# A change to a kernel

A Trainium2 kernel in raw Bass. Each change is traced through the code before it is run; then its result is given, and at the end why.

## The inputs

From the reference program:

~~~python
D_MODEL = 1024
BATCH = 1
SEQ = 256
DEPTH = 1
DEC_BATCH = 8
DEC_SEQ = 8
PAST_LEN = 2048
PAGE_SIZE = 128
HEAD_DIM = 64
MIX_WIDTH = D_MODEL
CONV_CH = MIX_WIDTH // 4
CONV_K = 31
NSA_HEADS = MIX_WIDTH // 2 // HEAD_DIM
NSA_KV_HEADS = max(1, NSA_HEADS // 4)
GQA_GROUP = NSA_HEADS // NSA_KV_HEADS
CMP_BLOCK = 64
SEL_BLOCK = 64
N_SEL = 16
WINDOW = 512
Q_BLOCK = 64
FORCE_SCORE = 1e4
RET_HEADS = MIX_WIDTH // 4 // HEAD_DIM
RET_CHUNK = 128
N_EXPERTS = 32
TOP_K = 4
D_FF = D_MODEL
SWIGLU_LIMIT = 7.0
SWIGLU_ALPHA = 1.702
MOE_BLOCK = 128
PLE_DIM = 256
DEEPNORM_ALPHA = (2 * DEPTH) ** 0.25
DEEPNORM_BETA = (8 * DEPTH) ** -0.25
LN_EPS = 1e-5
NEG_INF = -1e30
TINY = 1e-30
COL_CONV = 2 * CONV_CH
COL_Q = NSA_HEADS * HEAD_DIM
COL_KV = 6 * NSA_KV_HEADS * HEAD_DIM
COL_GATE = 3 * NSA_HEADS
COL_RET = 4 * RET_HEADS * HEAD_DIM
IN_COLS = COL_CONV + COL_Q + COL_KV + COL_GATE + COL_RET
kernel_name = 'hybrid_conv_nsa_retention_moe_decoder_step'
~~~

The reference program's inputs, by name, type and shape:

~~~text
x_prompt: float32 [1, 256, 1024]
x_sample: float32 [8, 8, 1024]
p_prompt: float32 [1, 1, 256, 256]
p_sample: float32 [1, 8, 8, 256]
cache_nsa_kv: float32 [1, 160, 128, 4, 2, 64]
cache_win_kv: float32 [1, 8, 512, 2, 2, 64]
state_ret: float32 [1, 8, 4, 64, 64]
state_conv: float32 [1, 8, 30, 256]
page_table: int32 [8, 16]
w_in: float32 [1, 1024, 2840]
w_out: float32 [1, 1024, 1024]
conv_w: float32 [1, 31, 256]
conv_b: float32 [1, 256]
conv_ln_g: float32 [1, 256]
conv_ln_b: float32 [1, 256]
ret_norm_g: float32 [1, 256]
ln1_g: float32 [1, 1024]
ln1_b: float32 [1, 1024]
w_router: float32 [1, 1024, 32]
b_router: float32 [1, 32]
w_up: float32 [1, 32, 1024, 2048]
b_up: float32 [1, 32, 2048]
w_down: float32 [1, 32, 1024, 1024]
b_down: float32 [1, 32, 1024]
w_ple: float32 [1, 256, 1024]
w_plg: float32 [1, 1024, 1024]
ln2_g: float32 [1, 1024]
ln2_b: float32 [1, 1024]
~~~

## The kernel

This version passes the check below. Parts that the changes do not touch are left out, as marked.

~~~python
import math
F = 4
D, NPR, NB, TS = 1024, 256, 8, 8
NSM = NB * TS
NT = NPR + NSM
KT = D // 128
HD, HEADS, KV, GQ = 64, 8, 2, 4
PAST, PAGE = 2048, 128
NPG = PAST // PAGE
WIN = 512
RH, CC, CK = 4, 256, 31
NE, TOPK, FF, PLE = 32, 4, 1024, 256
CAP = 128
# ... lines 14 to 16 left out
LIMIT, SALPHA = 7.0, 1.702
MT = [128, 128, 64]
# ... lines 19 to 33 left out
def constants():
# ... lines 35 to 55 left out
    ds = q[None, :] - q[:, None]
# ... lines 57 to 122 left out
def build(nc, A, O):
# ... lines 124 to 128 left out
    MUL, ADD, SUB, MAXOP = ALU.mult, ALU.add, ALU.subtract, ALU.max
    JOB = jobs()
    LAY, NCONST, NLATE, LATE = const_layout()
    TE, VE, SE, GE = nc.tensor, nc.vector, nc.scalar, nc.gpsimd
    ctx = ExitStack()
    with ctx:
        def sem(name):
            return ctx.enter_context(nc.semaphore(name))
# ... lines 137 to 146 left out
        y_split = ctx.enter_context(nc.sbuf_tensor("y_split", [128, YCOLS], f32r))
        arena = ctx.enter_context(nc.sbuf_tensor("arena", [128, SIZE], f32))
        page_ids = ctx.enter_context(nc.sbuf_tensor("page_ids", [1, NB * NPG], i32))
        items_i = ctx.enter_context(nc.sbuf_tensor("items_i", [1, 1], i32))
        top_i = ctx.enter_context(nc.sbuf_tensor("top_i", [128, 3, 8], u32))
        conv_w = ctx.enter_context(nc.sbuf_tensor("conv_w", [128, 2, CK + 1], f32))
        psum = ctx.enter_context(nc.psum_tensor("psum", [128, 8, 512], f32))
# ... lines 154 to 221 left out
        S, Qbd, Vnew = su.take(2688), su.take(NB, 64), su.take(128)
# ... lines 223 to 234 left out
        NI = ROUNDS * NE
        rank_all, gate_all = ec.take(3, NI + 8), ec.take(3, NI + 8)
# ... lines 237 to 240 left out
        slot_no, slot_fold, turner, turn_fold, few = ec.take(CAP), ec.take(CAP), ec.take(128), ec.take(128), ec.take(NI + 8)
        P, PG, PGT = ec.take(3, CAP), ec.take(3, CAP), ec.take(384)
        hu, gate_col = ec.take(2 * FF), ec.take(1)
        ln2 = split(hu, (2, D))
        gg, uu = ec.take(8, CAP), ec.take(8, CAP)
        act_sb = Cut(U0 + 6 * D, C0).take(8, CAP)
# ... lines 247 to 253 left out
        y_hi, y_lo = y_split[:, 0:D], y_split[:, D:2 * D]
        PT01 = y_split[:, 2 * D:].rearrange("p (m n) -> p m n", m=3)
# ... lines 256 to 276 left out
        ylo_ready, PT_ready = sem("ylo_ready"), sem("PT_ready")
        xlo_ready, act_hi_ready, act_lo_ready = sem("xlo_ready"), sem("act_hi_ready"), sem("act_lo_ready")
        P_ready, gathered, xg_ready = sem("P_ready"), sem("gathered"), sem("xg_ready")
        up_done, hu_ready, PG_turned, PGT_ready = sem("up_done"), sem("hu_ready"), sem("PG_turned"), sem("PGT_ready")
        hu_turned, g_ready, e_ready, act_ready = sem("hu_turned"), sem("g_ready"), sem("e_ready"), sem("act_ready")
        y_stored, var_ready, std_ready = sem("y_stored"), sem("var_ready"), sem("std_ready")
        y_ready, scattered, added, y_out = sem("y_ready"), sem("scattered"), sem("added"), sem("y_out")
# ... lines 284 to 309 left out
        def _(sp):
# ... lines 311 to 314 left out
            def page_loads(b, dst, part, here):
                with sp.Fori(0, NPG // 4) as k:
                    sp.load(page_regs, page_ids[0:1, bass.ds(k * 4 + b * NPG, 4)])
                    pages = [page_value(reg) for reg in page_regs]
                    for n, page in enumerate(pages):
                        sp.dma_start(dst[:, bass.ds(k * 1024 + n * 256, 256)],
                                     A["pages"][bass.ds(page, 1), :, part * 256:part * 256 + 256].rearrange("a p n -> (a p) n")).then_inc(here, 16)
# ... lines 322 to 386 left out
            n_items = sp.value_load(items_i[0:1, 0:1], min_val=NE, max_val=NI)
# ... lines 388 to 392 left out
            sp.wait_ge(hu_turned, n_items * 2)
            sp.dma_start(ln2, A["ln"][:, 2:4]).then_inc(ln2_in, 16)
        @block.tensor
        def _(pe):
            def mm(out, lhsT, rhs, start, stop):
                return TE.matmul(out, lhsT, rhs, start=start, stop=stop, skip_group_check=True)
# ... lines 399 to 405 left out
            for j in range(NTILE):
# ... lines 407 to 409 left out
                for k in range(KT):
                    last = mm(ps(job)[:, 0:NT], w_in[:, j % 4, k], xT[:, k], k == 0, k == KT - 1)
# ... lines 412 to 426 left out
            for p in range(4):
                last = mm(ps(("gates",))[:, 24 * p:24 * p + 24], const("pick", 4, 128)[0:64, p], gsig[0:64, 2], True, True)
# ... lines 429 to 431 left out
            half = [slice(b2 * 64, b2 * 64 + 64) for b2 in range(2)]
            def sample_cmp(p):
                job = ("sc", p)
                open_bank(pe, job)
                for b2 in range(2):
                    last = mm(ps(job)[half[b2], 0:32], Qbd[:, 2 * p + b2], cm[:, 2 * p + b2, 0], True, True)
# ... lines 438 to 444 left out
            def sample_importance(p):
# ... lines 446 to 448 left out
                close(mm(ps(job)[:, 0:32], const("headsum"), pcm, True, True), job)
            def sample_scores(p):
                for c in range(6):
                    job = ("sw", p, c)
                    open_bank(pe, job)
                    for b2 in range(2):
                        b = 2 * p + b2
                        pe.wait_ge(sel_here[b % 4], 16 * 17 * (b // 4 + 1))
                        if c == 0:
                            last = mm(ps(job)[half[b2], :], Qbd[:, b], win[:, b % 4, 0], True, True)
                        elif c == 1:
                            mm(ps(job)[half[b2], 0:64], Qbd[:, b], uT[:, TWK, NPR:NT], True, True)
                            last = mm(ps(job)[half[b2], 64:128], Qbd[:, b], uT[:, TSK, NPR:NT], True, True)
                        else:
                            q = 4 * (c - 2)
                            last = mm(ps(job)[half[b2], :], Qbd[:, b], sel_slot[b % 4][:, q:q + 4, 0], True, True)
                    close(last, job)
            def sample_output(p, b2):
                job, cols, b = ("o", p), half[b2], 2 * p + b2
                out = ps(job)[:, cols]
                mm(out, vcr[0:32, b2], PT[0:32, 21, cols], True, False)
                for t in range(21):
                    v = (win[:, b % 4, 1, t * 128:t * 128 + 128] if t < 4 else
                         Vnew if t == 4 else sel_slot[b % 4][:, t - 5, 1])
                    last = mm(out, v, PT[:, t, cols], False, t == 20)
# ... lines 474 to 509 left out
            def prompt_scores(qi, hh):
                i, g = hh % 4, hh // 4
                gp = slice(g * 64, g * 64 + 64)
# ... lines 513 to 516 left out
                mm(ps(job)[:, 0:Kq], q, uT[gp, TSK, 0:Kq], True, True)
                close(mm(ps(job)[:, 256:256 + Kq], q, uT[gp, TWK, 0:Kq], True, True), job)
            for qi in range(2):
                for g in range(2):
                    job = ("pc", qi, g)
                    open_bank(pe, job)
                    gp = slice(g * 64, g * 64 + 64)
                    for i in range(4):
                        last = mm(ps(job)[:, 4 * i:4 * i + 4], uT[gp, TQ + i, qi * 128:qi * 128 + 128], cmp_p[gp, 0], True, True)
# ... lines 526 to 548 left out
            def prompt_output(n):
# ... lines 550 to 552 left out
                for g in range(2):
                    m = 2 * n + g
                    gp = slice(g * 64, g * 64 + 64)
                    freed(pe, ("ppt", qi, i + 4 * g))
                    out = ps(job)[gp, 0:128]
                    mm(out, vcp[0:4, gp], pcT[0:4, 8 * qi + i + 4 * g], True, False)
                    for b2 in range(2):
                        for k in range(qi + 1):
                            last = mm(out, kvR[:, k, 3 + 2 * b2, gp], PTp[:, m % 4, b2 * (qi + 1) + k], False,
# ... lines 562 to 575 left out
            def head(hh):
                return slice((hh % 2) * 64, (hh % 2) * 64 + 64)
            for c in range(3):
                M = MT[c]
                for z in range(2):
                    job = ("att", c, z)
                    open_bank(pe, job)
                    for hh in (z, z + 2):
                        last = mm(ps(job)[0:M, hh * 128:hh * 128 + M], uT[head(hh), TRK + hh // 2, tok(c)],
# ... lines 585 to 592 left out
                for z in range(2):
# ... lines 594 to 596 left out
                    for hh in (z, z + 2):
                        out = ps(job)[0:M, hh * 64:hh * 64 + 64]
                        last = mm(out, attT[0:M, hh, 0:M], rvR[0:M, c, hh * 64:hh * 64 + 64], True, c != 1)
                        if c == 1:
                            last = mm(out, q_dec[head(hh), hh // 2], S1[head(hh), hh // 2], False, True)
                    close(last, job)
                if c < 2:
# ... lines 604 to 606 left out
                    for hh in range(RH):
                        last = mm(ps(job)[head(hh), (hh // 2) * 64:(hh // 2) * 64 + 64], kd[:, hh * 64:hh * 64 + 64],
                                  rvR[:, c, hh * 64:hh * 64 + 64], True, True)
                    close(last, job)
            for z in range(2):
                job = ("ri", z)
                open_bank(pe, job)
                for hh in (z, z + 2):
                    for b in range(NB):
                        last = mm(ps(job)[0:64, hh * 64:hh * 64 + 64], q_wide[head(hh), hh // 2, b],
                                  s_in[head(hh), hh // 2, b], b == 0, b == NB - 1)
                close(last, job)
            for hp in range(2):
                job = ("rS_s", hp)
                open_bank(pe, job)
                for hh in (2 * hp, 2 * hp + 1):
                    last = mm(ps(job)[head(hh), :], kd[0:64, hh * 64:hh * 64 + 64], v_wide[0:64, hh], True, True)
# ... lines 624 to 645 left out
            for m in range(3):
                freed(pe, ("mx", m))
                for c in range(2):
                    job = ("wo", m, c)
                    open_bank(pe, job)
                    for k in range(KT):
                        last = mm(ps(job)[0:MT[m], :], mixT[:, k, tok(m)], w_out[:, k, c * 512:c * 512 + 512], k == 0, k == KT - 1)
# ... lines 653 to 663 left out
            for m in range(3):
# ... lines 665 to 668 left out
                for k in range(KT):
                    last = mm(ps(job)[0:MT[m], 0:NE], hT[:, k, tok(m)], wr[:, k], k == 0, k == KT - 1)
# ... lines 671 to 673 left out
            for m in range(3):
                for c in range(2):
                    for what, w, x, K in (("plg", w_plg, hT, KT), ("ple", w_ple, pT, 2)):
                        job = (what, m, c)
                        open_bank(pe, job)
                        for k in range(K):
                            last = mm(ps(job)[0:MT[m], :], x[:, k, tok(m)], w[:, k, c * 512:c * 512 + 512], k == 0, k == K - 1)
                        close(last, job)
            pe.wait_ge(mask_ready, 3)
            for m in range(3):
                job = ("rank", m)
                open_bank(pe, job)
                for j in range(m + 1):
                    w = const("lower") if j == m else ones
                    last = mm(ps(job)[0:MT[m], 0:NE], w[0:MT[j], 0:MT[m]], Mk[0:MT[j], j], j == 0, j == m)
# ... lines 689 to 691 left out
            for j in range(3):
                last = mm(ps(job)[:, 0:NE], ones[0:MT[j], :], Mk[0:MT[j], j], j == 0, j == 2)
# ... lines 694 to 698 left out
            close(last, job)
            freed(pe, ("GT",))
            for m in range(3):
                for c in range(2):
                    job = ("bd", m, c)
                    open_bank(pe, job)
                    close(mm(ps(job)[0:MT[m], :], GTs[0:NE, tok(m)], bdn[0:NE, c * 512:c * 512 + 512], True, True), job)
            for job in list(JOB)[-8:]:
                freed(pe, job)
            def gather(i1):
                pe.wait_ge(P_ready, i1)
                for k in range(KT):
                    for m in range(3):
# ... lines 712 to 729 stand in the diff
                for k in range(KT):
                    pe.wait_ge(hi_ready, i * 12 + (k + 1))
                    for n_pass, (x, w) in enumerate(passes):
                        for n in range(4):
                            if w is w_lo and n == 0:
                                pe.wait_ge(lo_ready, i * 12 + (k + 7))
                            if w is w_lo and n == DVE_COLS // 512:
                                pe.wait_ge(lo_ready2, i * 12 + (k + 7))
                            final = k == KT - 1 and n_pass == len(passes) - 1
                            last = mm(psum[0:CAP, n, :], x[:, k], w[:, k % 3, n * 512:n * 512 + 512], k == 0 and n_pass == 0, final)
                            if final and n < 3:
                                last.then_inc(up_done, 1)
                    last.then_inc(chunk_used, 1)
            def down_product(i, passes):
                pe.wait_ge(PGT_ready, i + 1)
                pe.wait_ge(PT_ready, i + 2)
                for q in range(4):
# ... lines 747 to 751 left out
                    for n_pass, (x, w) in enumerate(passes):
                        for a, c in ((0, 0), (0, 1), (1, 0), (1, 1)):
# ... lines 754 to 758 left out
                            last = mm(psum[0:CAP, 4 + c, :], x[:, 2 * q + a], w[:, ch % 3, at:at + 512],
                                      q == 0 and n_pass == 0 and a == 0, q == 3 and n_pass == len(passes) - 1 and a == 1)
                    last.then_inc(chunk_used, 1)
            gather(1)
            n_ready = items_ready
            pe.wait_ge(n_ready, 1)
            n_items = pe.value_load(items_i[0:1, 0:1], min_val=NE, max_val=NI)
            with pe.Fori(0, ROUNDS) as r:
                with pe.If(n_items > r * NE):
                    with pe.Fori(0, NE) as e:
                        i = r * NE + e
                        many_slots = pe.value_load(many_i[0:1, bass.ds(i, 1)], min_val=0, max_val=1)
                        with pe.If(many_slots > 0):
# ... lines 772 to 797 stand in the diff
            def root(n, v):
                act.wait_ge(var_ready, n + 1)
                SE.activation(v, v, ACT.Sqrt).then_inc(std_ready, 1)
            def take(job, *pairs):
                full(act, job)
                for dst, src in pairs:
                    last = SE.activation(dst, src, ACT.Copy)
                last.then_inc(bank_free[bank(job)], 1)
            def tile_load(j):
                act.dma_start(w_in[:, j % 4], A["w_in"][j]).then_inc(w_in_here[j % 4], 16)
            act.dma_start(xT, A["xT"]).then_inc(x_in, 16)
            for j in range(4):
                tile_load(j)
# ... lines 811 to 814 left out
            for j in range(NTILE):
                full(act, ("proj", j))
                scale = 0.125 if j in (TQ, TQ + 1, TQ + 2, TQ + 3, TRK, TRK + 1) else 1.0
                SE.activation(uT[:, j], ps(("proj", j))[:, 0:NT], ACT.Copy, scale=scale).then_inc(bank_free[bank(("proj", j))], 1)
# ... lines 819 to 822 left out
            SE.activation(uT[:, TG:TG + 2], uT[:, TG:TG + 2], ACT.Sigmoid).then_inc(conv_e, 1)
            for m in range(3):
# ... lines 825 to 829 left out
                SE.activation(gsig[0:M, m], gateR[0:M, m], ACT.Sigmoid).then_inc(gsig_ready, 1)
# ... lines 831 to 836 left out
            def exp_s(p, n):
                a, b = ((0, 576), (576, 2688))[n]
                act.wait_ge(s_max, 2 * p + n + 1)
                SE.activation(S[:, a:b], S[:, a:b], ACT.Exp, bias=nmx[:, n + 1:n + 2],
                              accum_out=sums[:, n + 1:n + 2]).then_inc(s_exp, 1)
            def scale_s(p, n):
                a, b = ((0, 576), (576, 2688))[n]
                act.wait_ge(s_fac, 2 * p + n + 1)
                SE.activation(S[:, a:b], S[:, a:b], ACT.Copy, scale=fac[:, n + 1:n + 2]).then_inc(s_scaled, 1)
            for p in range(4):
                exp_s(p, 0)
                act.wait_ge(cmp_max, p + 1)
                SE.activation(st, st, ACT.Exp, bias=nmx[:, 0:1], accum_out=sums[:, 0:1]).then_inc(cmp_exp, 1)
# ... lines 850 to 860 left out
            SE.activation(pcs, pcs, ACT.Exp).then_inc(pc_exp, 1)
            def soften(m):
                Kq = 128 * (m // 8 + 1)
                for b2 in range(2):
                    act.wait_ge(p_max, 2 * m + b2 + 1)
                    SE.activation(Sp[:, m % 4, b2, 0:Kq], Sp[:, m % 4, b2, 0:Kq], ACT.Exp, bias=nmxp[:, m % 4, b2:b2 + 1],
                                  accum_out=sump[:, m % 4, b2:b2 + 1]).then_inc(p_exp, 1)
            def scale_p(m):
                act.wait_ge(p_fac, m + 1)
                Kq = 128 * (m // 8 + 1)
                for b2 in range(2):
                    last = SE.activation(Sp[:, m % 4, b2, 0:Kq], Sp[:, m % 4, b2, 0:Kq], ACT.Copy, scale=facp[:, m % 4, b2:b2 + 1])
# ... lines 873 to 887 left out
            SE.activation(sig[:, 0:2], rgR[:, 0:2], ACT.Sigmoid).then_inc(ret_e, 1)
            SE.activation(sig[0:64, 2], rgR[0:64, 2], ACT.Sigmoid).then_inc(ret_e, 1)
# ... lines 890 to 893 left out
            for m in range(3):
                act.wait_ge(convn_in, m + 1)
                M = MT[m]
                SE.activation(sig[0:M, m], convR[0:M, m], ACT.Sigmoid).then_inc(conv_sig, 1)
            for m in range(3):
                root(6 + m, rstd2[0:MT[m]])
            for m in range(3):
                M = MT[m]
                act.wait_ge(top_ready, m + 1)
                SE.activation(g4[0:M, 0:4], top8[0:M, 0:4], ACT.Exp, bias=r1[0:M, 0:1], accum_out=r1[0:M, 1:2]).then_inc(top_exp, 1)
            for m in range(3):
                M = MT[m]
                for c in range(2):
# ... lines 907 to 910 left out
                    SE.activation(sg[0:M, 0:512], ps(job)[0:M], ACT.Sigmoid).then_inc(bank_free[bank(job)], 1)
            def gathered_copy(i1):
                act.wait_ge(gathered, i1)
                SE.activation(x_hi.rearrange("p (a k) n -> p a (k n)", a=2), psum[:, 6:8, :], ACT.Copy).then_inc(xg_ready, 1)
            def high(i, c):
                act.wait_ge(w_here[c % 6], i * 32 + (c // 6 * 16 + 16))
                act.wait_ge(chunk_used, i * 12 + (c + 1))
                SE.activation(w_hi[:, c % 3], chunk_in[c % 6], ACT.Copy).then_inc(hi_ready, 1)
# ... lines 919 to 925 left out
            n_items = act.value_load(items_i[0:1, 0:1], min_val=NE, max_val=NI)
            with act.Fori(0, ROUNDS) as r:
                with act.If(n_items > r * NE):
                    with act.Fori(0, NE) as e:
                        i = r * NE + e
                        for c in range(3, 10):
                            high(i, c)
                        for n in range(4):
                            if n < 3:
                                act.wait_ge(up_done, i * 3 + (n + 1))
                            else:
                                act.wait_ge(chunk_used, i * 12 + (KT + 3))
# ... lines 938 to 952 stand in the diff
                            high(i, c)
                        act.wait_ge(PGT_ready, i + 1)
                        SE.activation(y_hi.rearrange("p (c n) -> p c n", c=2), psum[:, 4:6, :], ACT.Copy, scale=gate_col).then_inc(y_ready, 1)
            for c in (3, 4, 5):
                act.wait_ge(w_here[c], n_items * 32 + 16)
            for m in range(3):
                root(9 + m, rstd2[0:MT[m]])
        @block.vector
        def _(dve):
            seen = steps(dve, dve_step)
            def take(job, *pairs):
                full(dve, job)
# ... lines 965 to 969 left out
            def inverse_root(seen, out, var):
                roots[0] += 1
                VE.tensor_scalar(out, var, EPS, None, ADD).then_inc(var_ready, 1)
                dve.wait_ge(std_ready, roots[0])
                seen(VE.reciprocal(out, out))
            def normed(seen, src, dst, n, width, mvt, stt, rs):
# ... lines 976 to 980 left out
                seen(VE.tensor_scalar(dst, src, mvt[:, 0:1], rs, SUB, MUL))
# ... lines 982 to 984 left out
            def cache_means(b):
                dve.wait_ge(cmp_here[b % 2], 16 * NPG * (b // 2 + 1))
                for kind in range(2):
                    last = VE.tensor_reduce(cm[:, b, kind].rearrange("p (a b) -> p a b", b=2),
                                            cmp_slot[:, b % 2, :, kind].rearrange("p a (b s) -> p a b s", b=2), AX, ADD)
# ... lines 990 to 1000 left out
            for k in range(2):
                last = VE.tensor_tensor(convS[:, k, :, CK - 1:], uT[:, TA + k, NPR:NT].rearrange("p (b t) -> p b t", t=TS),
                                        uT[:, TG + k, NPR:NT].rearrange("p (b t) -> p b t", t=TS), MUL)
# ... lines 1004 to 1011 left out
            for kind, t in enumerate((TCK, TCV)):
                seen(VE.tensor_reduce(cmp_p[:, kind], uT[:, t, 0:NPR].rearrange("p (n s) -> p n s", s=64), AX, ADD))
# ... lines 1014 to 1016 left out
            for g in range(2):
                gp = slice(g * 64, g * 64 + 64)
                last = VE.tensor_copy(Qbd[gp, :, g * 32:g * 32 + 32].rearrange("p b (i t) -> p b i t", t=TS),
                                      uT[gp, TQ:TQ + 4, NPR:NT].rearrange("p i (b t) -> p b i t", t=TS))
# ... lines 1021 to 1024 left out
            VE.tensor_tensor(gtmp, ps(("gates",))[:, 0:96].rearrange("p (a b) -> p a b", a=4),
                             const("headmask").unsqueeze(1).to_broadcast([128, 4, 24]), MUL).then_inc(bank_free[bank(("gates",))], 1)
            freed(dve, ("gates",))
            for p in range(4):
                last = VE.tensor_reduce(gs[:, p], gtmp[:, p].rearrange("p (h c) -> p c h", c=3), AX, ADD)
            seen(last)
            def add_bias(p):
                if p:
                    full(dve, ("pt", p - 1, 5))
                for c in range(6):
                    job = ("sw", p, c)
                    full(dve, job)
                    if c == 0:
                        last = VE.tensor_tensor(S[:, 0:512], ps(job), const("tabwin"), ADD)
                    elif c == 1:
                        last = VE.tensor_tensor(S[:, 512:640], ps(job)[:, 0:128], const("tabnew", 4, 128)[:, p], ADD)
                    else:
                        at = 640 + 512 * (c - 2)
                        last = VE.scalar_tensor_tensor(out=S[:, at:at + 512], in0=ps(job), scalar=const("chunkbase")[:, c - 2:c - 1],
                                                       in1=const("tabsel"), op0=ADD, op1=ADD)
                    last.then_inc(bank_free[bank(job)], 1)
                    if c == 1:
                        freed(dve, job)
                        seen(VE.tensor_reduce(mx[:, 1:2], S[:, 0:576], AX, MAXOP))
                        VE.tensor_scalar(nmx[:, 1:2], mx[:, 1:2], -1.0, None, MUL).then_inc(s_max, 1)
                freed(dve, ("sw", p, 5))
            def compressed(p):
                job = ("sc", p)
                full(dve, job)
                VE.tensor_tensor(st, ps(job)[:, 0:32], const("tabcmp"), ADD).then_inc(bank_free[bank(job)], 1)
                freed(dve, job)
                seen(VE.tensor_reduce(mx[:, 0:1], st, AX, MAXOP))
                VE.tensor_scalar(nmx[:, 0:1], mx[:, 0:1], -1e29, -1.0, MAXOP, MUL).then_inc(cmp_max, 1)
                factor(p, 0)
                dve.wait_ge(cmp_exp, p + 1)
                seen(VE.tensor_scalar(fac[:, 0:1], sums[:, 0:1], TINY, None, MAXOP))
# ... lines 1061 to 1064 left out
            def select(p):
# ... lines 1066 to 1073 left out
                seen(VE.tensor_scalar(selb, score3[:, 0:32], -2.0, -NEG, ALU.is_equal, MUL))
                seen(VE.tensor_scalar(selb, selb, -NEG, None, SUB))
                blocks = S[:, 640:2688].rearrange("p (n s) -> p n s", s=64)
                seen(VE.tensor_tensor(blocks, blocks, selb.unsqueeze(2).to_broadcast([128, 32, 64]), ADD))
                seen(VE.tensor_reduce(mx[:, 2:3], S[:, 576:2688], AX, MAXOP))
                VE.tensor_scalar(nmx[:, 2:3], mx[:, 2:3], -1.0, None, MUL).then_inc(s_max, 1)
            def factor(p, n):
                dve.wait_ge(s_exp, 2 * p + n + 1)
                f = fac[:, n + 1:n + 2]
                seen(VE.tensor_scalar(f, sums[:, n + 1:n + 2], TINY, None, MAXOP))
# ... lines 1084 to 1088 left out
            for p in range(4):
# ... lines 1090 to 1101 left out
                cols = slice(NPR + 16 * p, NPR + 16 * p + 16)
                full(dve, ("o", p))
                for g in range(2):
                    gp = slice(g * 64, g * 64 + 64)
                    last = VE.tensor_copy(mixT[gp, 2:6, cols].rearrange("p i (b t) -> p i b t", b=2),
                                          src[gp, :, g].rearrange("p b i t -> p i b t"))
                last.then_inc(bank_free[bank(("o", p))], 1)
            def prompt_scores(n):
# ... lines 1110 to 1117 left out
                VE.scalar_tensor_tensor(out=Sp[:, n % 4, :, 0:Kq], in0=dist.unsqueeze(1).to_broadcast([128, 2, Kq]),
                                        scalar=NSLOPE[hh], in1=ps(job).rearrange("p (a b) -> p a b", a=2)[:, :, 0:Kq],
                                        op0=MUL, op1=ADD).then_inc(bank_free[bank(job)], 1)
                freed(dve, job)
                seen(VE.tensor_reduce(mxp[:, n % 4], Sp[:, n % 4, :, 0:Kq], AX, MAXOP))
                VE.tensor_scalar(nmxp[:, n % 4], mxp[:, n % 4], -1.0, None, MUL).then_inc(p_max, 2)
            def prompt_factor(n):
# ... lines 1125 to 1127 left out
                seen(VE.tensor_scalar(f, sump[:, n % 4], TINY, None, MAXOP))
# ... lines 1129 to 1131 left out
            for qi in range(2):
                for g in range(2):
                    job = ("pc", qi, g)
                    full(dve, job)
                    for i in range(4):
                        last = VE.scalar_tensor_tensor(out=pcs[:, 8 * qi + 4 * g + i], in0=const("distcmp", 2, 4)[:, qi], scalar=NSLOPE[4 * g + i],
                                                       in1=ps(job)[:, 4 * i:4 * i + 4], op0=MUL, op1=ADD)
                    last.then_inc(bank_free[bank(job)], 1)
            freed(dve, ("pc", 1, 1))
            seen(VE.tensor_reduce(mc8, pcs, AX, MAXOP))
            seen(VE.tensor_scalar(mc8, mc8, -1e29, None, MAXOP))
            VE.tensor_tensor(pcs, pcs, mc8.unsqueeze(2).to_broadcast([128, 16, 4]), SUB).then_inc(pc_max, 1)
# ... lines 1144 to 1146 left out
            seen(VE.tensor_reduce(sc8, pcs, AX, ADD))
            seen(VE.tensor_scalar(sc8, sc8, TINY, None, MAXOP))
# ... lines 1149 to 1151 left out
            VE.tensor_tensor(pcs, pcs, sc8.unsqueeze(2).to_broadcast([128, 16, 4]), MUL).then_inc(pc_ready, 1)
# ... lines 1153 to 1186 left out
            for c in range(2):
                if c:
                    full(dve, ("rS", 0))
                VE.tensor_tensor(heads(kd), heads(rkR[:, c]), const("kdec").unsqueeze(2).to_broadcast([128, RH, 64]), MUL)\
# ... lines 1191 to 1199 left out
                else:
                    full(dve, job)
                    for hp in range(2):
                        last = VE.scalar_tensor_tensor(out=S2[:, hp], in0=S1[:, hp], scalar=const("cdec")[:, hp:hp + 1],
                                                       in1=ps(job)[:, hp * 64:hp * 64 + 64], op0=MUL, op1=ADD)
                    last.then_inc(bank_free[bank(job)], 1)
            VE.tensor_tensor(heads(kd[0:64]), heads(rkR[0:64, 2]), const("kdec_s")[0:64].unsqueeze(2).to_broadcast([64, RH, 64]), MUL)
            for hp in range(2):
                VE.tensor_tensor(q_wide[:, hp], uT[:, TRQ + hp, NPR:NT].unsqueeze(1).to_broadcast([128, NB, 64]),
                                 const("qmask", 2, NB, 64)[:, hp], MUL)
            for hh in range(RH):
                last = VE.tensor_tensor(v_wide[0:64, hh], rvR[0:64, 2, hh * 64:hh * 64 + 64].unsqueeze(1).to_broadcast([64, NB, 64]),
                                        const("bmask")[0:64].unsqueeze(2).to_broadcast([64, NB, 64]), MUL)
# ... lines 1213 to 1215 left out
            for z in range(2):
# ... lines 1217 to 1219 left out
                VE.tensor_tensor(o, o, heads(ps(job)[0:64, 0:256])[:, z::2], ADD).then_inc(bank_free[bank(job)], 1)
                freed(dve, job)
            dve.wait_ge(sin_in, 16)
            for hp in range(2):
                job = ("rS_s", hp)
                full(dve, job)
                VE.scalar_tensor_tensor(out=s_in[:, hp], in0=s_in[:, hp], scalar=const("cdec_s")[:, hp:hp + 1],
                                        in1=ps(job).rearrange("p (b e) -> p b e", b=NB), op0=MUL, op1=ADD)\
# ... lines 1228 to 1230 left out
            for m in range(3):
# ... lines 1232 to 1237 left out
                for hh in range(RH):
                    x = retR[0:M, m, hh * 64:hh * 64 + 64]
                    last = VE.tensor_scalar(x, x, mv[0:M, hh, 0:1], rstd[0:M, hh:hh + 1], SUB, MUL)
# ... lines 1241 to 1248 left out
            for m in range(3):
# ... lines 1250 to 1253 left out
                VE.tensor_tensor(convR[0:M, m], convR[0:M, m], vecs[0:M, 1], ADD).then_inc(convn_in, 1)
# ... lines 1255 to 1258 left out
            for m in range(3):
                M, job = MT[m], ("mx", m)
                t = slice(m * 128, m * 128 + M)
# ... lines 1262 to 1266 left out
            for m in range(3):
                M = MT[m]
                for c in range(2):
# ... lines 1270 to 1272 left out
                    VE.scalar_tensor_tensor(out=z, in0=z, scalar=ALPHA, in1=ps(job)[0:M], op0=MUL, op1=ADD).then_inc(bank_free[bank(job)], 1)
# ... lines 1274 to 1276 left out
                VE.tensor_tensor(h[0:M, m], h[0:M, m], ln[0:M, 1], ADD).then_inc(h_ready, 1)
# ... lines 1278 to 1285 left out
            for m in range(3):
                M, job = MT[m], ("router", m)
                full(dve, job)
                VE.tensor_tensor(lg[0:M], ps(job)[0:M, 0:NE], br[0:M], ADD).then_inc(bank_free[bank(job)], 1)
# ... lines 1290 to 1296 left out
                for k in range(TOPK):
                    last = VE.scalar_tensor_tensor(out=Mk[0:M, m], in0=const("iota")[0:M, 0:NE], scalar=idxf[0:M, k:k + 1], in1=Mk[0:M, m],
                                                   op0=ALU.is_equal, op1=ADD)
# ... lines 1300 to 1305 left out
                for k in range(TOPK):
                    seen(VE.tensor_scalar(etmp[0:M], const("iota")[0:M, 0:NE], idxf[0:M, k:k + 1], g4[0:M, k:k + 1], ALU.is_equal, MUL))
                    seen(VE.tensor_tensor(G[0:M, m], G[0:M, m], etmp[0:M], ADD))
            for m in range(3):
                M = MT[m]
                for c in range(2):
                    cols = slice(c * 512, c * 512 + 512)
# ... lines 1313 to 1316 left out
                    VE.tensor_tensor(acc[0:M, m, cols], s, ps(job)[0:M], MUL).then_inc(bank_free[bank(job)], 1)
                    freed(dve, job)
                    seen(VE.scalar_tensor_tensor(out=acc[0:M, m, cols], in0=h[0:M, m, cols], scalar=ALPHA,
                                                 in1=acc[0:M, m, cols], op0=MUL, op1=ADD))
            seen(VE.memset(rank_all, -1e4))
            seen(VE.memset(gate_all, 0.0))
            for m in range(3):
                M, job = MT[m], ("rank", m)
                full(dve, job)
                VE.scalar_tensor_tensor(out=lg[0:M], in0=ps(job)[0:M, 0:NE], scalar=1e4, in1=Mk[0:M, m], op0=ADD, op1=MUL)\
                    .then_inc(bank_free[bank(job)], 1)
                freed(dve, job)
                for r in range(ROUNDS):
                    VE.tensor_scalar(rank_all[0:M, m, r * NE:(r + 1) * NE], lg[0:M], -1e4 - CAP * r, None, ADD)
                    last = VE.tensor_copy(gate_all[0:M, m, r * NE:(r + 1) * NE], G[0:M, m])
# ... lines 1332 to 1335 left out
            for n in range(ROUNDS):
                last = VE.tensor_scalar(few[:, n * NE:(n + 1) * NE], ps(job)[:, 0:NE], float(CAP * n + CAP // 2), -1.0, ALU.is_gt, ADD)
            seen(last)
            seen(VE.tensor_scalar(slot_no[:, 0:NI + 8], few, 1.0, None, ADD))
            seen(VE.tensor_copy(many_i[0:1, 0:NI + 8], slot_no[0:1, 0:NI + 8]))
# ... lines 1341 to 1344 left out
            VE.tensor_reduce(r1[:, 3:4], ps(job)[:, 0:NE], AX, MAXOP).then_inc(bank_free[bank(job)], 1)
            freed(dve, job)
            seen(VE.tensor_scalar(lg[:, 0:ROUNDS], const("iota")[:, 0:ROUNDS], float(CAP), r1[:, 3:4], MUL, ALU.is_lt))
            seen(VE.tensor_reduce(r1[:, 4:5], lg[:, 0:ROUNDS], AX, ADD))
            seen(VE.tensor_scalar(r1[:, 4:5], r1[:, 4:5], float(NE), None, MUL))
            VE.tensor_copy(items_i[0:1, 0:1], r1[0:1, 4:5]).then_inc(items_ready, 1)
            take(("GT",), (GTs[0:NE], ps(("GT",))[0:NE, 0:NT]))
            for m in range(3):
                M = MT[m]
                for c in range(2):
                    job = ("bd", m, c)
                    full(dve, job)
# ... lines 1357 to 1379 stand in the diff
            def low(i, c):
                dve.wait_ge(hi_ready, i * 12 + (c + 1))
                VE.tensor_tensor(w_lo[:, c % 3, 0:DVE_COLS], chunk_in[c % 6][:, 0:DVE_COLS], w_hi[:, c % 3, 0:DVE_COLS].bitcast(f32), SUB)\
                    .then_inc(lo_ready, 1)
            def low_parts(x, hi, lo, many_slots, hi_there, count, ready):
                with dve.If(many_slots > 0):
                    dve.wait_ge(hi_there, count)
                    VE.tensor_tensor(lo, x, hi.bitcast(f32), SUB).then_inc(ready, 1)
                with dve.If(many_slots < 1):
                    dve.wait_ge(hi_there, count)
                    VE.tensor_tensor(hi[:, :, CAP // 2:], x[:, :, CAP // 2:], hi[:, :, CAP // 2:].bitcast(f32), SUB).then_inc(ready, 1)
# ... lines 1391 to 1396 stand in the diff
            gathered_low(1, dve.value_load(many_i[0:1, 0:1], min_val=0, max_val=1))
            n_items = dve.value_load(items_i[0:1, 0:1], min_val=NE, max_val=NI)
            LINKS = 10
            def add_item(i, m):
                dve.wait_ge(scattered, i * 3 + (m + 1))
                a = acc[0:MT[m], m].rearrange("p (c n) -> p c n", c=2)
                at = (6, 4, 6)[m]
                VE.tensor_tensor(a, a, psum[0:MT[m], at:at + 2, :], ADD).then_inc(added, 1)
            with dve.Fori(0, ROUNDS) as r:
                with dve.If(n_items > r * NE):
# ... lines 1407 to 1451 stand in the diff
            dve.wait_ge(added, n_items * 3 + 3)
            dve.wait_ge(ln2_in, 16)
            for m in range(3):
                M = MT[m]
                a = acc[0:M, m]
                normed(tail, a, a, 2, D, mv2[0:M], stats2[0:M], rstd2[0:M])
                tail(VE.tensor_tensor(a, a, ln2[0:M, 0], MUL))
                VE.tensor_tensor(a, a, ln2[0:M, 1], ADD).then_inc(y_out, 1)
        @block.gpsimd
        def _(pool):
            seen = steps(pool, pool_step)
            pool.dma_start(O["win_s"][:, 0:WIN - TS], A["cache_win"][:, TS:WIN]).then_inc(wincopy_out, 16)
            pool.wait_ge(conv_in, 48)
            pool.wait_ge(conv_ready, 1)
            full(pool, ("rowsC", 2))
            for k in range(2):
                parts = [(convY[:, k, 0:NPR], conv_t, lambda t, k=k: convP[:, k, t:t + NPR]),
                         (convY[:, k, NPR:NT].rearrange("p (b t) -> p b t", t=TS),
                          conv_t[:, 0:NSM].rearrange("p (b t) -> p b t", t=TS), lambda t, k=k: convS[:, k, :, t:t + TS])]
                for dst, tmp, src in parts:
                    seen(GE.tensor_scalar(dst, src(0), conv_w[:, k, 0:1], conv_w[:, k, CK:CK + 1], MUL, ADD))
                    for t in range(1, CK):
                        seen(GE.tensor_scalar(tmp, src(t), conv_w[:, k, t:t + 1], None, MUL))
                        seen(GE.tensor_tensor(dst, dst, tmp, ADD))
# ... lines 1476 to 1494 left out
            def low(i, c):
                pool.wait_ge(hi_ready, i * 12 + (c + 1))
                GE.tensor_tensor(w_lo[:, c % 3, DVE_COLS:], chunk_in[c % 6][:, DVE_COLS:], w_hi[:, c % 3, DVE_COLS:].bitcast(f32), SUB)\
                    .then_inc(lo_ready2, 1)
            for c in range(3):
                low(0, c)
            pool.wait_ge(items_ready, 1)
            n_items = pool.value_load(items_i[0:1, 0:1], min_val=NE, max_val=NI)
            with pool.Fori(0, ROUNDS) as r:
                with pool.If(n_items > r * NE):
                    with pool.Fori(0, NE) as e:
                        for c in range(3, 15):
                            low(r * NE + e, c)
# ... lines 1508 to 1516 left out
def lay_out(x):
# ... lines 1518 to 1525 left out
    for name, n in (("a", 256), ("g", 256), ("q", 512), ("kv", 768), ("gate", 24), ("rq", 256), ("rk", 256), ("rv", 256), ("rg", 256)):
# ... lines 1527 to 1530 left out
    cols = [q[:, :, i].reshape(D, 128) for i in range(4)] + [kv[:, 0], kv[:, 2], kv[:, 4]]
    cols += [at["rq"], at["rk"], at["a"], at["g"], kv[:, 1], kv[:, 3], kv[:, 5], at["gate"], np.zeros((D, 104), w.dtype), at["rv"], at["rg"]]
    cols = np.concatenate(cols, 1)
    assert cols.shape == (D, NTILE * 128)
    w_in = cols.reshape(KT, 128, NTILE, 128).transpose(2, 1, 0, 3)
# ... lines 1536 to 1563 left out
OUTPUTS = dict(y=(NT, D), nsa_p=(NPR, 4, 128), nsa_s=(NSM, 4, 128), win_p=(NPR, 2, 128), win_s=(NB, WIN, 256),
# ... lines 1565 to 1585 left out
~~~

## The check

Each version is built for the chip and then run in the instruction-level simulator with its race detector on. The run must end, and the outputs must be finite and agree with the reference within bounds. A version can fail by a data race, a semaphore race, a deadlock, NaN or inf, wrong values, a read of memory that it has not written, or a refusal by the build. The simulator fills memory that was never written with NaN and refuses most reads of bytes that still belong to an earlier tile.

## Change 1, to the kernel above

~~~diff
--- before.py
+++ after.py
@@ -712,18 +712,25 @@
                         last = mm(psum[:, 6 + k // 4, (k % 4) * CAP:(k % 4 + 1) * CAP], h[0:MT[m], m, k * 128:k * 128 + 128],
                                   P[0:MT[m], m], m == 0, m == 2)
                 last.then_inc(gathered, 1)
-            def scatter(i):
-                pe.wait_ge(y_ready, i + 1)
-                pe.wait_ge(ylo_ready, i + 1)
-                pe.wait_ge(PT_ready, i + 1)
-                for m in range(3):
-                    if m == 2:
-                        pe.wait_ge(added, i * 3 + 1)
-                    for c in range(2):
-                        out = psum[:, (6, 4, 6)[m] + c, :]
-                        mm(out, PT01[:, m], y_hi[:, c * 512:c * 512 + 512], True, False)
-                        last = mm(out, PT01[:, m], y_lo[:, c * 512:c * 512 + 512], False, True)
-                    last.then_inc(scattered, 1)
+            def scatter(i, m):
+                if m == 0:
+                    pe.wait_ge(y_ready, i + 1)
+                    pe.wait_ge(ylo_ready, i + 1)
+                    pe.wait_ge(PT_ready, i + 1)
+                if m == 2:
+                    pe.wait_ge(added, i * 3 + 1)
+                for c in range(2):
+                    out = psum[:, (6, 4, 6)[m] + c, :]
+                    mm(out, PT01[:, m], y_hi[:, c * 512:c * 512 + 512], True, False)
+                    last = mm(out, PT01[:, m], y_lo[:, c * 512:c * 512 + 512], False, True)
+                last.then_inc(scattered, 1)
+            def turn_hidden(i, half_):
+                pe.wait_ge(hu_ready, i * 4 + (2 * half_ + 2))
+                for s in range(2):
+                    for j in range(4 * half_, 4 * half_ + 4):
+                        cols = hu[:, 2 * j * 128 + s:2 * (j + 1) * 128:2]
+                        last = mm(psum[:, 2 * half_ + s, (j % 4) * CAP:(j % 4 + 1) * CAP], cols, turner, True, True)
+                last.then_inc(hu_turned, 1)
             def up_product(i, passes):
                 pe.wait_ge(xg_ready, i + 1)
                 pe.wait_ge(xlo_ready, i + 1)
@@ -772,26 +779,24 @@
                             up_product(i, ((x_hi, w_hi), (x_lo, w_hi), (x_hi, w_lo)))
                         with pe.If(many_slots < 1):
                             up_product(i, ((x_hi, w_hi), (x_hi, w_lo)))
-                        scatter(i)
+                        scatter(i, 0)
+                        scatter(i, 1)
+                        pe.wait_ge(P_ready, i + 2)
+                        turn_hidden(i, 0)
+                        scatter(i, 2)
                         pe.wait_ge(added, i * 3 + 2)
-                        pe.wait_ge(P_ready, i + 2)
                         for m in range(3):
                             last = turn(psum[:, 4, tok(m)], PG[0:MT[m], m])
                         last.then_inc(PG_turned, 1)
-                        pe.wait_ge(hu_ready, i * 4 + 4)
-                        for half_ in range(2):
-                            for s in range(2):
-                                for j in range(4 * half_, 4 * half_ + 4):
-                                    cols = hu[:, 2 * j * 128 + s:2 * (j + 1) * 128:2]
-                                    last = mm(psum[:, 2 * half_ + s, (j % 4) * CAP:(j % 4 + 1) * CAP], cols, turner, True, True)
-                            last.then_inc(hu_turned, 1)
+                        turn_hidden(i, 1)
                         pe.wait_ge(added, i * 3 + 3)
                         gather(i + 2)
                         with pe.If(many_slots > 0):
                             down_product(i, ((act_hi, w_hi), (act_lo, w_hi), (act_hi, w_lo)))
                         with pe.If(many_slots < 1):
                             down_product(i, ((act_hi, w_hi), (act_hi, w_lo)))
-            scatter(n_items)
+            for m in range(3):
+                scatter(n_items, m)
         @block.scalar
         def _(act):
             seen = steps(act, act_step)
@@ -938,15 +943,14 @@
                             last = SE.activation(hu[0:CAP, n * 512:n * 512 + 512], psum[0:CAP, n, :], ACT.Copy)
                             last.then_inc(hu_ready, 1)
                         high(i, 10)
-                        act.wait_ge(PG_turned, i + 1)
-                        SE.activation(PGT[:, 0:NT], psum[:, 4, 0:NT], ACT.Copy, accum_out=gate_col).then_inc(PGT_ready, 1)
                         for half_ in range(2):
+                            js = slice(4 * half_, 4 * half_ + 4)
                             act.wait_ge(g_ready, i * 2 + (half_ + 1))
-                            js = slice(4 * half_, 4 * half_ + 4)
                             SE.activation(act_sb[:, js], gg[:, js], ACT.Sigmoid, scale=SALPHA).then_inc(e_ready, 1)
-                        for half_ in range(2):
+                            if half_ == 0:
+                                act.wait_ge(PG_turned, i + 1)
+                                SE.activation(PGT[:, 0:NT], psum[:, 4, 0:NT], ACT.Copy, accum_out=gate_col).then_inc(PGT_ready, 1)
                             act.wait_ge(act_ready, i * 2 + (half_ + 1))
-                            js = slice(4 * half_, 4 * half_ + 4)
                             SE.activation(act_hi[:, js], act_sb[:, js], ACT.Copy).then_inc(act_hi_ready, 1)
                         gathered_copy(i + 2)
                         for c in range(11, 15):
@@ -1357,23 +1361,21 @@
                     a = acc[0:M, m, c * 512:c * 512 + 512]
                     VE.tensor_tensor(a, a, ps(job)[0:M], ADD).then_inc(bank_free[bank(job)], 1)
                     freed(dve, job)
-            def choose(seen, out, i, gated):
-                for m in range(3):
-                    M = MT[m]
-                    if gated:
-                        last = VE.tensor_scalar(out[0:M, m, 0:CAP], slot_no[0:M], rank_all[0:M, m, bass.ds(i, 1)],
-                                                gate_all[0:M, m, bass.ds(i, 1)], ALU.is_equal, MUL)
-                    else:
-                        last = VE.tensor_scalar(out[0:M, m], slot_no[0:M], rank_all[0:M, m, bass.ds(i, 1)],
-                                                None, ALU.is_equal)
-                return last
+            def choose(out, i, gated, m):
+                M = MT[m]
+                rank = rank_all[0:M, m, bass.ds(i, 1)]
+                if gated:
+                    return VE.tensor_scalar(out[0:M, m], slot_no[0:M], rank, gate_all[0:M, m, bass.ds(i, 1)], ALU.is_equal, MUL)
+                return VE.tensor_scalar(out[0:M, m], slot_no[0:M], rank, None, ALU.is_equal)
             def number_slots(seen, i):
                 seen(VE.scalar_tensor_tensor(out=slot_no, in0=slot_fold, scalar=few[:, bass.ds(i, 1)], in1=const("iota"), op0=MUL, op1=ADD))
             number_slots(seen, 0)
-            choose(seen, P, 0, False).then_inc(P_ready, 1)
+            for m in range(3):
+                last = choose(P, 0, False, m)
+            last.then_inc(P_ready, 1)
             dve.wait_ge(rows_out, 16 * 13)
+            VE.memset(gate_col, 0.0)
             VE.memset(y_hi.bitcast(f32), 0.0).then_inc(y_ready, 1)
-            VE.memset(y_lo.bitcast(f32), 0.0).then_inc(ylo_ready, 1)
             VE.memset(PT01.bitcast(f32), 0.0).then_inc(PT_ready, 1)
             VE.memset(r1[:, 6:7], 0.0).then_inc(chunk_used, 3)
             VE.memset(r1[:, 7:8], 0.0).then_inc(lo_ready, 6)
@@ -1391,6 +1393,10 @@
             def gathered_low(i1, many_slots):
                 low_parts(psum[:, 6:8, :].rearrange("p a (k n) -> p (a k) n", n=CAP), x_hi, x_lo, many_slots,
                           xg_ready, i1, xlo_ready)
+            def weighted_low(i):
+                dve.wait_ge(y_ready, i + 1)
+                VE.scalar_tensor_tensor(out=y_lo.rearrange("p (c n) -> p c n", c=2), in0=psum[:, 4:6, :], scalar=gate_col,
+                                        in1=y_hi.rearrange("p (c n) -> p c n", c=2).bitcast(f32), op0=MUL, op1=SUB).then_inc(ylo_ready, 1)
             for c in range(3):
                 low(0, c)
             dve.wait_ge(items_ready, 1)
@@ -1407,45 +1413,61 @@
                     with dve.Fori(0, NE) as e:
                         i = r * NE + e
                         lseen = steps(dve, dve_loop, i * LINKS)
-                        dve.wait_ge(gathered, i + 1)
                         many_here = dve.value_load(many_i[0:1, bass.ds(i, 1)], min_val=0, max_val=1)
                         many_next = dve.value_load(many_i[0:1, bass.ds(i + 1, 1)], min_val=0, max_val=1)
+                        low(i, 3)
                         VE.scalar_tensor_tensor(out=turner, in0=turn_fold, scalar=few[:, bass.ds(i, 1)], in1=ident, op0=MUL, op1=ADD)
-                        lseen(choose(lseen, PG, i, True))
+                        choose(PG, i, True, 0)
+                        low(i, 4)
+                        choose(PG, i, True, 1)
+                        lseen(choose(PG, i, True, 2))
+                        low(i, 5)
                         number_slots(lseen, i + 1)
-                        choose(lseen, P, i + 1, False).then_inc(P_ready, 1)
-                        for c in range(3, 10):
-                            low(i, c)
-                        for m in range(3):
-                            add_item(i, m)
+                        dve.wait_ge(gathered, i + 1)
+                        choose(P, i + 1, False, 0)
+                        low(i, 6)
+                        choose(P, i + 1, False, 1)
+                        choose(P, i + 1, False, 2).then_inc(P_ready, 1)
+                        low(i, 7)
+                        weighted_low(i)
+                        low(i, 8)
+                        low(i, 9)
+                        add_item(i, 0)
+                        add_item(i, 1)
                         bias = bup[:, bass.ds(e, 1)].rearrange("p a (s j) -> p (a s) j", s=2)
-                        for half_ in range(2):
+                        def gate_part(half_):
                             js = slice(4 * half_, 4 * half_ + 4)
-                            g_t, u_t = (psum[:, 2 * half_ + s, :].rearrange("p (j n) -> p j n", j=4) for s in range(2))
-                            gate, up_, sg_ = gg[:, js], uu[:, js], act_sb[:, js]
                             dve.wait_ge(hu_turned, i * 2 + (half_ + 1))
-                            lseen(VE.tensor_tensor(gate, g_t, bias[:, 0, js].unsqueeze(2).to_broadcast([128, 4, CAP]), ADD))
-                            VE.tensor_scalar(gate, gate, LIMIT, None, ALU.min).then_inc(g_ready, 1)
-                            lseen(VE.tensor_tensor(up_, u_t, bias[:, 1, js].unsqueeze(2).to_broadcast([128, 4, CAP]), ADD))
-                            lseen(VE.tensor_scalar(up_, up_, LIMIT, -LIMIT, ALU.min, MAXOP))
-                            lseen(VE.scalar_tensor_tensor(out=up_, in0=up_, scalar=1.0, in1=gate, op0=ADD, op1=MUL))
+                            lseen(VE.tensor_tensor(gg[:, js], psum[:, 2 * half_, :].rearrange("p (j n) -> p j n", j=4),
+                                                   bias[:, 0, js].unsqueeze(2).to_broadcast([128, 4, CAP]), ADD))
+                            VE.tensor_scalar(gg[:, js], gg[:, js], LIMIT, None, ALU.min).then_inc(g_ready, 1)
+                        def up_part(half_):
+                            js = slice(4 * half_, 4 * half_ + 4)
+                            lseen(VE.tensor_tensor(uu[:, js], psum[:, 2 * half_ + 1, :].rearrange("p (j n) -> p j n", j=4),
+                                                   bias[:, 1, js].unsqueeze(2).to_broadcast([128, 4, CAP]), ADD))
+                            lseen(VE.tensor_scalar(uu[:, js], uu[:, js], LIMIT, -LIMIT, ALU.min, MAXOP))
+                            lseen(VE.scalar_tensor_tensor(out=uu[:, js], in0=uu[:, js], scalar=1.0, in1=gg[:, js], op0=ADD, op1=MUL))
                             dve.wait_ge(e_ready, i * 2 + (half_ + 1))
-                            VE.tensor_tensor(sg_, up_, sg_, MUL).then_inc(act_ready, 1)
-                            if half_ == 0:
-                                dve.wait_ge(PG_turned, i + 1)
-                                VE.tensor_scalar(PT01.rearrange("p m n -> p (m n)")[:, 0:NT], psum[:, 4, 0:NT], 0.0, None, ALU.is_gt)\
-                                    .then_inc(PT_ready, 1)
-                        for half_ in range(2):
+                            VE.tensor_tensor(act_sb[:, js], uu[:, js], act_sb[:, js], MUL).then_inc(act_ready, 1)
+                        def hidden_low(half_):
                             js = slice(4 * half_, 4 * half_ + 4)
                             low_parts(act_sb[:, js], act_hi[:, js], act_lo[:, js], many_here,
                                       act_hi_ready, i * 2 + (half_ + 1), act_lo_ready)
+                        gate_part(0)
+                        add_item(i, 2)
+                        up_part(0)
+                        dve.wait_ge(PG_turned, i + 1)
+                        VE.tensor_scalar(PT01.rearrange("p m n -> p (m n)")[:, 0:NT], psum[:, 4, 0:NT], 0.0, None, ALU.is_gt)\
+                            .then_inc(PT_ready, 1)
+                        gate_part(1)
+                        hidden_low(0)
+                        up_part(1)
+                        hidden_low(1)
                         gathered_low(i + 2, many_next)
                         for c in range(10, 15):
                             low(i, c)
-                        dve.wait_ge(y_ready, i + 2)
-                        VE.scalar_tensor_tensor(out=y_lo.rearrange("p (c n) -> p c n", c=2), in0=psum[:, 4:6, :], scalar=gate_col,
-                                                in1=y_hi.rearrange("p (c n) -> p c n", c=2).bitcast(f32), op0=MUL, op1=SUB).then_inc(ylo_ready, 1)
                         assert lseen.count[0] == LINKS
+            weighted_low(n_items)
             for m in range(3):
                 add_item(n_items, m)
             tail = steps(dve, dve_tail)
~~~

### Trace

1. The hunks in order.
- TensorE functions: `scatter` takes one `m`, with its three waits under `m == 0` (banks 6-7, 4-5, 6-7). The new `turn_hidden` waits `hu_ready` at `i*4+2` or `i*4+4` and writes banks 0-1 or 2-3.
- TensorE loop: the order becomes scatter 0, scatter 1, `P_ready`, turn 0, scatter 2, PG turn (bank 4), turn 1, gather, down product.
- ScalarE loop: the halves are fused, and the `PGT` copy of bank 4 moves inside half 0.
- VectorE prologue: `choose` takes one `m`; `memset(gate_col)` is added; the `y_lo` memset and its `ylo_ready` increment go.
- New `weighted_low(i)`: waits `y_ready` at `i+1`, reads banks 4-5, `gate_col` and `y_hi`, writes `y_lo`.
- VectorE loop: reordered, the `gathered` wait moves down, and `weighted_low(n_items)` follows the loop.

2. Counts. `LINKS = 10`: one `lseen(choose)`, one `number_slots`, and per half one in `gate_part` plus three in `up_part`, so 2 + 2·4 = 10. `ylo_ready` gets one increment per trip. In trip 0 `weighted_low(0)` brings it to 1, which `scatter(0, 0)` needs. Trip 15 gives 16. After the loop it reaches `n_items+1`, which the final scatter needs. The counts of `scattered`, `added` and `hu_turned` per trip stay 3, 3 and 2.

3. Can the later `weighted_low` deadlock against the up product? It stands between `low(i,7)` and `low(i,8)`. It waits for `y_ready` at `i+1`, given by the last ScalarE instruction of trip `i-1`, or by the memset for trip 0. That instruction needs nothing from trip `i` of VectorE. `low(i,8)` needs `high(i,8)`, which waits `chunk_used` at `12i+9`. With the seed of 3, that is chunk 5 consumed, which needs only `low(i,5)`. The cycle does not close.

4. Does the interleaved middle deadlock? TensorE turn 0 needs `hu_ready` at `4i+2`, which depends on the up product. Scatter 2 needs `added` at `3i+1` from `add_item(i,0)`. The PG turn needs `3i+2` from `add_item(i,1)`; both come before `gate_part(0)`. `add_item(i,2)` needs scatter 2, which TensorE issues without waiting for anything later. ScalarE runs sigmoid 0 (`g_ready`), then `PGT` (`PG_turned`), then `act_hi` 0 (`act_ready` from `up_part(0)`, which needs `e_ready` from sigmoid 0). Sigmoid 1 follows and needs `gate_part(1)`, which needs turn 1, issued after the PG turn. `hidden_low(0)` needs `act_hi` 0, already issued. `up_part(1)` needs sigmoid 1. Every wait is met in this order.

5. Banks 0-3. Turn 0 writes banks 0 and 1 once `hu_ready` is `4i+2`, that is after ScalarE has copied banks 0 and 1. It reads `hu` columns below 2·4·128 = 1024, exactly those copies. Turn 1 waits `4i+4` for banks 2-3 and columns 1024 to 2047. ScalarE may still read banks 2-3 during turn 0, and these are different banks.

6. Banks 4-5 across trips. `weighted_low(i)` reads the down product of trip `i-1`. The next writer is `scatter(i, 1)`, issued after the `ylo_ready` wait in `scatter(i, 0)`. ScalarE's read for `y_hi` completes before `y_ready`. `gate_col` is rewritten by `PGT` of trip `i`, behind `PG_turned`, which follows that same `ylo_ready` wait. The `y_lo` write must follow the scatter of trip `i-1`: `add_item(i-1, 2)` waited `scattered` at `3i`.

7. `PG`, `turner` and `P` without the early `gathered` wait. `PG` and `turner` were last read by the PG turn and turn 1 of trip `i-1`. VectorE waited `PG_turned` at `i` and `hu_turned` at `2i` in that trip. `P` is read by the gather, and `dve.wait_ge(gathered, i + 1)` stands directly before `choose(P, i + 1, False, 0)`. `P_ready` at `i+2` is awaited before turn 0, so `turner` and `PG` are covered. `slot_no` is rewritten after `lseen(choose(PG, i, True, 2))`.

8. Bank 4 after the PG turn has two readers: the ScalarE `PGT` copy and the VectorE `is_gt` into `PT01`. Both wait only `PG_turned`. The Trainium skill's page "PSUM — Partial Sum Buffer" states that two engines on one bank and quadrant collide even when both read. Before the change ScalarE issued `PGT` ahead of sigmoid 0, and VectorE had waited `e_ready` from that sigmoid before its read. After the change `PGT` comes after sigmoid 0. VectorE's `e_ready` wait no longer reaches it, and `is_gt` waits on neither `PGT_ready` nor `act_hi_ready`. Both reads are released by the same increment and cover the same partitions of bank 4. Nothing orders them, from trip 0 onward.

9. The new first read in trip 0. `weighted_low(0)` reads all of `psum[:, 4:6, :]`, where formerly `y_lo` was set to zero. `gather(1)` writes banks 6-7 and the up product banks 0-3, so banks 4-5 hold whatever the earlier jobs left. The mapping `bank(job)` is left out, so whether all 128 partitions and 512 columns were written cannot be shown. Printed jobs such as `("wo", 0, c)`, `("sw", p, 0)` and `("bd", 0, c)` write whole banks, so written, finite data is plausible. Finite data times `gate_col` = 0 minus `y_hi` = 0 gives 0. Earlier writers are covered by `full(dve, job)` in the `bd` loop, whatever the omitted mapping, since matmuls complete in order.

10. `memset(gate_col)` carries no increment. Its reader waits `y_ready` at 1, incremented on completion of the next VectorE memset. The Trainium skill's page "VectorE: DVE Perf Modes" says a semaphore or an intervening instruction removes the stale read, and both are present. `gate_col` lies in the arena, and the memset follows the `rows_out` wait; the earlier users of those bytes are left out.

11. Same-engine neighbours. `up_part` reads `gg` written by the `min` with `g_ready`; two `lseen` links lie between, as before. The gated `choose` writes `out[0:M, m]`, which is `CAP` wide, the same as `0:CAP`. No operand is newly illegal, and `weighted_low` has one PSUM input.

12. Weighing. No deadlock or count mismatch appears. The trip-0 read of banks 4-5 comes earliest, but its failure rests on unseen lines and is only possible. The pair of reads of bank 4 in step 8 has lost its ordering in the printed lines and is unordered on every schedule. Both accesses are reads, so the remaining doubt is whether the check counts them as a bank conflict. The forecast is a PSUM bank conflict between the `PGT` copy and the `PT01` compare in trip 0.

Verdict before the run: it fails with a data race (chance of passing: 36 in 100).

### Result

The version failed with a data race.

~~~text
PsumBankConflict: PSUM bank conflict (core 0): DVE READ(psum) and the earlier Activation READ(psum) both use PSUM bank 4, partitions 0-31, and nothing orders them: the earlier instruction is Activation instruction #213 and engine DVE is only synchronized with Activation instructions through #212.
Prior Instruction I-4059 : ACT Activation wait:S[PG_turned]>=R[Activation_tmp_4056] out=[dt.float32@arena_set+26935:[[34144, 128], [1, 320]], dt.float32@arena_set+29367:[[34144, 128], [1, 1]]] in=[dt.float32@psum_set+2048:[[4096, 128], [1, 320]], 0, 1, 0] func=ActivationFunctionType.Copy  update:S[PGT_ready]++1
Current Instruction I-5659 : DVE TensorScalarPtr wait:S[PG_turned]>=R[DVE_tmp_5477] out=[dt.float32r@y_split_set+2048:[[2432, 128], [1, 320]]] in=[dt.float32@psum_set+2048:[[4096, 128], [1, 320]], 0] op0=AluOpType.is_gt reverse0=False op1=AluOpType.bypass reverse1=False apply_transpose=False is_tensor_scalar_addr=False is_scalar_tensor_tensor=False is_tensor_tensor_scan=False negate_second_output=False  update:S[PT_ready]++1
~~~

## Trying a fix

Step 8 found this fault: Activation #213 (I-4059) is the `PGT` copy, DVE I-5659 the `is_gt` compare, and #212 fits sigmoid 0, reached through `e_ready`. The compare must also wait for `PGT_ready`, which leaves ScalarE's new order intact.

~~~diff
--- before.py
+++ after.py
@@ -1458,4 +1458,5 @@
                         up_part(0)
                         dve.wait_ge(PG_turned, i + 1)
+                        dve.wait_ge(PGT_ready, i + 1)
                         VE.tensor_scalar(PT01.rearrange("p m n -> p (m n)")[:, 0:NT], psum[:, 4, 0:NT], 0.0, None, ALU.is_gt)\
                             .then_inc(PT_ready, 1)
~~~

`PGT_ready` reaches `i + 1` when the ScalarE read of bank 4 completes, so the compare follows it. No cycle arises: `PGT` needs only `g_ready` from `gate_part(0)` and `PG_turned`, both reached before the compare. No count changes, and later `PGT_ready` increments come in ScalarE order. The reads in `weighted_low` and `gathered_low` already wait for the matching ScalarE copies. Left-out lines and a fault hidden further on remain the risk. Chance of passing: 88 in 100.

The patched version passed the check.

The run confirms that waiting on `PGT_ready` closes the reported conflict and that no second fault follows in the check; the patched version was not run on a chip. The patch cures the fault, giving up only the illegal overlap. The kept `PG_turned` wait is redundant, since `PGT` already waits for it. "`PGT` needs only" is too narrow: `high(i, 10)` also precedes it. Moving `PGT` back ahead of sigmoid 0 would also mend it.

## Why change 1 failed

The rule is in the message and in the Trainium skill's page "PSUM — Partial Sum Buffer": two engines must not use one bank and quadrant at once, even when both read. That page reports a collision error and wrong read data on trn2, so a chip can meet this fault whenever the two overlap (not run). Before the change the copy preceded the half-0 sigmoid, so the `e_ready` wait covered it.

The trace in hindsight. Step 8 decided it and named the pair. In step 3, "which needs only `low(i,5)`" is too narrow: the product of chunk 5 also waits for `hi_ready`, `lo_ready2`, `xg_ready` and `xlo_ready`. None of these needs `weighted_low(i)`, so the conclusion of no cycle holds. The result settles step 12's doubt: two reads count as a conflict. Steps 9 and 10 rested on left-out lines; the patched version keeps `weighted_low(0)` and `memset(gate_col)`, so the simulator accepts both.

To carry over. When instructions are reordered on an engine, check each PSUM bank and quadrant that two engines access, two reads included: an order that came from a wait on a later instruction of the other engine is lost once the access moves behind that instruction, unless another wait covers it.
